# A change to a kernel

A Trainium2 kernel in raw Bass. Each change is traced through the code before it is run; then its result is given, and at the end why.

## The inputs

From the reference program:

~~~python
D_MODEL = 1024
BATCH = 1
SEQ = 1024
DEPTH = 1
EXPAND = 2
D_INNER = EXPAND * D_MODEL
D_CONV = D_INNER // 2
D_RET = D_INNER - D_CONV
RET_HEADS = 4
RET_QK_DIM = 256
RET_V_DIM = D_RET // RET_HEADS
CONV_WIDTH = 31
CHUNK = 128
ROPE_BASE = 10000.0
NORM_EPS = 1e-6
N_IN = 3 * D_CONV + 2 * RET_HEADS * RET_QK_DIM + 2 * D_RET
_first_inputs = first_inputs
_narrow_inputs = first_inputs
CHUNK_2 = 64
D_MIX = D_MODEL
HEAD_DIM = 64
GROUP_W = D_MIX // 4
A_GROUPS = GROUP_W // HEAD_DIM
A_BLOCK = 128
B_HEADS = GROUP_W // HEAD_DIM
B_PREV_CHUNKS = 8
B_BAND = (B_PREV_CHUNKS + 1) * CHUNK_2
REL_CLIP = 128
C_HEADS = GROUP_W // HEAD_DIM
IDX_HEADS = 8
IDX_DIM = 64
TOPK_MAX = 256
Q_BLOCK = 128
T5_BUCKETS = 32
T5_MAX_DIST = 128
N_MEM = 256
M_HEADS = GROUP_W // HEAD_DIM
DEEPNORM_ALPHA = (2 * DEPTH) ** 0.25
DEEPNORM_BETA = (8 * DEPTH) ** -0.25
LN_EPS = 1e-5
D_IN = sum(SPLITS)
_first_inputs_2 = second_inputs
_narrow_inputs_2 = second_inputs
CHUNK_3 = 64
D_FF = 2816
def setup_inputs(seed=0):
    out = dict(first_inputs(seed))
    for name, value in second_inputs(seed + 1).items():
        if name != "x":
            out[name + "_2"] = value
    for name, value in third_inputs(seed + 2).items():
        if name != "x":
            out[name + "_3"] = value
    return out
def setup_inputs(seed=0):
    import zlib
    import numpy as np
    out = dict(_drawn_inputs(seed))
    spreads = {}
    factors = {}
    for name, (base, spread) in spreads.items():
        noise = np.random.default_rng([zlib.crc32(name.encode()), seed]).standard_normal(out[name].shape)
        drawn = base * np.exp(spread * noise) if base else spread * noise
        out[name] = __import__('jax').numpy.asarray(drawn.astype(out[name].dtype))
    for name, factor in factors.items():
        out[name] = (out[name] * factor).astype(out[name].dtype)
    return out
~~~

## The kernel

This version passes the check below. Parts that the changes do not touch are left out, as marked.

~~~python
from contextlib import ExitStack
import numpy as np
import concourse.bass as bass
from concourse import mybir
F32 = mybir.dt.float32
F32R = mybir.dt.float32r
I32 = mybir.dt.int32
ACT = mybir.ActivationFunctionType
ALU = mybir.AluOpType
AXX = mybir.AxisListType.X
P = 128
S = 1024
D = 1024
KT = D // P
TT = S // P
# ... lines 16 to 18 left out
HEADS = 4
RET_DK = 256
# ... lines 21 to 26 left out
FT = D_FF // P
LEVELS = 7
POOL_WINDOWS = (2, 4, 8, 16)
# ... lines 30 to 42 left out
class Count:
    def __init__(self, eng, sem):
        self.eng, self.sem, self.n = eng, sem, 0
    def then(self, ins):
        self.n += 1
        ins.then_inc(self.sem, 1)
        self.eng.wait_ge(self.sem, self.n)
# ... lines 50 to 56 left out
def build(nc, a, out):
    top = ExitStack()
    held = []
    def sem(name):
        held.append(nc.alloc_semaphore(name))
        return held[-1]
# ... lines 63 to 66 left out
    def at(kb, name, shape, dt=F32):
        size = 4 * int(np.prod(shape[1:]))
        assert kb * 1024 + size <= 206 * 1024, (name, kb, size)
        return nc.alloc_sbuf_tensor_at(name, shape, dt, offset=17 * 1024 + int(kb * 1024))
    with top:
        cols = at(0, "cols", [P, N_COLS])
        ident = at(2.5, "ident", [P, P])
# ... lines 74 to 79 left out
        pair = [top.enter_context(nc.psum_tensor(f"pair{i}", [P, 2, HALF], F32)) for i in range(4)]
# ... lines 81 to 115 left out
        with nc.Block() as block:
            @block.sync
            def _(sp):
                sp.dma_start(cols[:], a["cols"]).then_inc(consts_in, 16)
                sp.dma_start(ident[:], a["ident"]).then_inc(consts_in, 16)
# ... lines 121 to 127 left out
            def _(act):
# ... lines 129 to 139 left out
                nc.scalar.activation(rstd[:], ss[:], ACT.Sqrt, bias=eps6[:], scale=1.0 / D).then_inc(std_done, 1)
                act.wait_ge(diag_done, 1)
                for k in range(KT):
# ... lines 143 to 145 left out
                    nc.scalar.activation(u_raw[:, k % 2, :], flat(pair[(3 + k) % 4]), ACT.Identity,
                                         bias=msum[:, k:k + 1], scale=g1[:, k:k + 1]).then_inc(xt_free, 1)
# ... lines 148 to 235 left out
        def products(bank, w, x, k, n_k, first=True, last=True):
# ... lines 237 to 289 left out
        qk = nc.dram_tensor("qk", (2 * KT, P, S), F32, kind="Internal").ap()
# ... lines 291 to 322 left out
        with nc.Block() as block:
# ... lines 324 to 370 left out
            def _(act):
                def high_part(n):
# ... lines 373 to 375 left out
                    nc.scalar.activation(slot_view(w_parts[0], n), slot_view(wt, n), ACT.Copy).then_inc(job_hi, 1)
# ... lines 377 to 380 left out
                for n in range(N_JOBS):
# ... lines 382 to 388 left out
                    elif n < V0:
# ... lines 390 to 395 left out
                        nc.scalar.activation(qk_st[:, 2 * (i % 2) + s, :], flat(pair_of(n)), ACT.Copy,
                                             scale=1.0 if i < KT // 2 else RET_DK ** -0.5).then_inc(evac, 1)
                    elif n < G0:
                        m = n - V0
                        if m % KT == KT - 1:
                            for t in range(TT):
                                act.wait_ge(v_mm, m // KT * TT + t + 1)
                                nc.scalar.activation(v[:, t, m // KT * HALF:(m // KT + 1) * HALF],
                                                     pair[t // 2][:, t % 2, :], ACT.Copy).then_inc(evac, 1)
# ... lines 405 to 419 left out
            def _(dve):
# ... lines 421 to 423 left out
                def half_taps(count):
                    for i, j, n in taps[at_tap[0]:at_tap[0] + count]:
# ... lines 426 to 432 left out
                        if j == 0:
                            nc.vector.tensor_scalar(acc, x, w, cols[:, bcol + i:bcol + i + 1], ALU.mult,
                                                    ALU.add).then_inc(conv_step, 1)
                            continue
                        dst = acc if j < CONV_W - 1 else aT[:, i, PAD + lo:PAD + lo + HALF]
                        nc.vector.scalar_tensor_tensor(dst, x, w, acc, ALU.mult, ALU.add).then_inc(conv_step, 1)
                    at_tap[0] = min(at_tap[0] + count, len(taps))
                def rotate(i):
# ... lines 441 to 453 left out
                    nc.vector.tensor_tensor(x2, x2, rot1[:], ALU.add).then_inc(rot_step, 1)
# ... lines 455 to 472 left out
                        dve.wait_ge(trig_in, 32)
                    if GLU <= n < V0 and n % 2:
                        rotate((n - GLU) // 2)
                    if n:
                        half_taps(6 if is_row(n) else 13 if n % 2 == 0 or n >= G0 else 11 if n < GLU else 3)
                half_taps(len(taps))
# ... lines 479 to 485 stand in the diff
        ret_mask = at(195, "ret_mask", [P, HEADS, P])
        kd = at(197, "kd", [P, HEADS, RET_DK])
        onorm = at(201, "onorm", [P, HEADS, RET_DK])
        dec = at(205, "dec", [P, 2 * HEADS])
# ... lines 490 to 496 stand in the diff
                                                       sem("ot_ok"), sem("gated"))
# ... lines 498 to 605 stand in the diff
                        chain.mark(nc.vector.bn_stats(stat6[:, h, :], o))
                    chain.settle()
                    for h in range(HEADS):
                        chain.mark(nc.vector.bn_aggr(mv[:, h, :], stat6[:, h, :]))
                    chain.settle()
                    chain.then(nc.vector.tensor_tensor(rs[:, 3, :], mv[:, :, 1], dec[:, 0:HEADS], ALU.mult))
                    nc.vector.tensor_tensor(rs[:, 0, :], rs[:, 3, :], dec[:, 0:HEADS], ALU.mult).then_inc(var_ok, 1)
                    if c < TT - 1:
# ... lines 614 to 621 stand in the diff
                    if c:
                        dve.wait_ge(ot_mm, c)
                    for h in range(HEADS):
# ... lines 625 to 630 stand in the diff
                    pool.wait_ge(ot_ok, KT * (c + 1))
                    pool.wait_ge(gate_in, 16 * (c + 1))
                    y = yrT[:, :, c * P:(c + 1) * P]
                    nc.gpsimd.tensor_tensor(y, y, gate_c[:], ALU.mult).then_inc(gated, 1)
        cT = aT[:, :, PAD:]
        ycT = at(85, "ycT", [P, KT, S])
        sq = at(117, "sq", [P, 2, S])
        inv = at(125, "inv", [P, S])
# ... lines 639 to 648 left out
        with nc.Block() as block:
# ... lines 650 to 680 left out
            def _(act):
# ... lines 682 to 687 left out
                nc.scalar.activation(inv[:], flat(pair[3]), ACT.Sqrt, bias=eps6[:]).then_inc(std_ok, 1)
                for k in range(KT):
                    act.wait_ge(scaled_ok, k + 1)
                    nc.scalar.activation(cT[:, k, :], cT[:, k, :], ACT.Silu, bias=col("conv_ln_b", k),
                                         scale=col("conv_ln_g", k)).then_inc(act_ok, 1)
                    act.wait_ge(act_ok, k + 1)
                    nc.scalar.activation(c_hi[:, k, :], cT[:, k, :], ACT.Copy).then_inc(c_hi_ok, 1)
# ... lines 695 to 700 left out
            def _(dve):
# ... lines 702 to 706 left out
                nc.vector.reciprocal(inv[:], inv[:]).then_inc(inv_ok, 1)
                dve.wait_ge(inv_ok, 1)
                for k in range(KT + 1):
                    if k < KT:
                        dve.wait_ge(sq_ok, k + 1)
                        nc.vector.tensor_tensor(cT[:, k, :], cT[:, k, :], inv[:], ALU.mult).then_inc(scaled_ok, 1)
# ... lines 713 to 723 left out
        def project_out(tag, lhs, w_tile, w_order, w_loads, res_src, xt, tmp, small, g_bc, b_bc, g_src, b_src, dst,
# ... lines 725 to 730 left out
            norm_in, norm_sd, h_ok, tr_mm, tr_ok, h_out = (sem(tag + "_var"), sem(tag + "_sd"), sem(tag + "_h"),
# ... lines 732 to 735 left out
            st = small[:, 0:12]
# ... lines 737 to 740 left out
            with nc.Block() as block:
                @block.sync
                def _(sp):
# ... lines 744 to 749 left out
                    for t in range(TT):
# ... lines 751 to 753 left out
                        if t + ring < TT:
                            if hT is not None:
                                sp.wait_ge(tr_mm, t + 1)
# ... lines 757 to 759 left out
                def _(pe):
                    def transposes(t):
# ... lines 762 to 767 left out
                        last.then_inc(tr_mm, 1)
# ... lines 769 to 801 left out
                def evacuate(act, t):
                    act.wait_ge(tr_mm, t + 1)
                    nc.scalar.activation((hT[0] if parts else hT)[:, :, t * P:(t + 1) * P],
                                         flat(pair[2]).rearrange("p (k s) -> p k s", s=P), ACT.Copy).then_inc(tr_ok, 1)
                @block.scalar
                def _(act):
                    for i, (to, src) in enumerate(vecs):
                        act.dma_start(to[:], bcast(src, 0, D)).then_inc(vec_in, 16)
                    if split:
                        act.wait_ge(*early)
                        for n, k in enumerate(w_order):
# ... lines 813 to 815 left out
                            nc.scalar.activation(split["w"][0][:, k, :], w_tile(k), ACT.Copy).then_inc(part_hi, 1)
                            nc.scalar.activation(split["x"][0][:, k, :], split["raw"][:, k, :], ACT.Copy)\
                                .then_inc(part_hi, 1)
                    for t in range(TT):
                        if first_norm:
# ... lines 821 to 823 left out
                            nc.scalar.activation(sd, sq_, ACT.Sqrt, bias=eps6[:], scale=1.0 / D).then_inc(norm_sd, 1)
# ... lines 825 to 831 left out
                def _(dve):
# ... lines 833 to 848 left out
                    for t in range(TT):
# ... lines 850 to 853 left out
                        if first_norm:
# ... lines 855 to 857 left out
                            nc.vector.tensor_tensor(x_, x_, tmp[:], ALU.add).then_inc(res_ok, 1)
# ... lines 859 to 861 left out
                        else:
                            nc.vector.scalar_tensor_tensor(x_, x_, alpha, y_, ALU.mult, ALU.add).then_inc(res_ok, 1)
# ... lines 864 to 869 left out
                        nc.vector.bn_aggr(mv_, st).then_inc(norm_in, 1)
# ... lines 871 to 874 left out
                        nc.vector.scalar_tensor_tensor(x_, x_, rv, b_bc[:], ALU.mult, ALU.add).then_inc(h_ok, 1)
# ... lines 876 to 927 left out
        with nc.Block() as block:
# ... lines 929 to 1010 left out
            def _(act):
                def row_evacuation(step, n):
                    for t in range(TT):
                        j = step * TT + t
                        act.wait_ge(row_mm, j + 1)
                        nc.scalar.activation(row2[:, t, n * NR:(n + 1) * NR], pair[2 + j % 4 // 2][:, j % 2, 0:NR],
                                             ACT.Copy).then_inc(row_ok, 1)
                act.sem_inc(ix_out, 2)
                act.wait_ge(bq_ok, 1)
                for i in range(5):
                    o = chan("iq", i) if i < 4 else chan("ik")
                    act.wait_ge(ix_mm, i + 3)
                    nc.scalar.activation(chT[:, o, :], flat(pair[i % 2]), ACT.Identity, bias=col("b_in_2", o),
                                         scale=0.125 if i < 4 else 1.0).then_inc(ix_out, 1)
# ... lines 1025 to 1032 left out
                for m in range(2):
                    act.wait_ge(memT_mm, m + 1)
                    nc.scalar.activation(memT[:, :, m * P:(m + 1) * P],
                                         flat(pair[m]).rearrange("p (k s) -> p k s", s=P), ACT.Copy).then_inc(memT_ok, 1)
                for i in range(4):
                    act.wait_ge(kv_mm, i + 1)
                    nc.scalar.activation((kmT if i < 2 else vm)[:, i % 2, :], pair[2 + i // 2][:, i % 2, 0:MEM],
                                         ACT.Copy).then_inc(kv_ok, 1)
# ... lines 1041 to 1043 left out
                for name, count, func, scale in groups:
                    for i in range(count):
                        o = chan(name, i)
                        act.wait_ge(p2_mm, n + 3)
                        nc.scalar.activation(chT[:, o, :], flat(pair[n % 2]), func, bias=col("b_in_2", o),
                                             scale=scale).then_inc(p2_out, 1)
                        n += 1
            @block.vector
            def _(dve):
# ... lines 1053 to 1056 left out
                nc.vector.tensor_scalar(iws[:], row2[:, :, R2["iw"][0]:N_R2], float(8 ** -0.5), None,
                                        ALU.mult).then_inc(iws_ok, 1)
                dve.wait_ge(iws_ok, 1)
                for n, (t, g) in enumerate(logits):
# ... lines 1061 to 1066 left out
                    else:
                        dve.wait_ge(acc_ok, n)
                        nc.vector.scalar_tensor_tensor(sc, relu[:, n % 2, 0:w], iws[:, t, g:g + 1], sc, ALU.mult,
                                                       ALU.add).then_inc(acc_ok, 1)
# ... lines 1071 to 1105 left out
        with nc.Block() as block:
# ... lines 1107 to 1118 left out
            def _(dve):
# ... lines 1120 to 1134 left out
                chain.mark(nc.vector.reciprocal(rva, sda))
                chain.settle()
                for t in range(TT):
                    nc.vector.scalar_tensor_tensor(row2[:, t, 0:MEM], row2[:, t, 0:MEM], rva[:, t:t + 1], a_b_bc[:],
                                                   ALU.mult, ALU.add).then_inc(a_v_ok, 1)
                for c in range(2):
                    dve.wait_ge(a_mm, TT * (c + 1))
                    chain.then(nc.vector.tensor_tensor(mixedT[:, c, :], flat(pair[c]), chT[:, chan("a_u", c), :],
                                                       ALU.mult))
                    chain.then(nc.vector.tensor_tensor(mixedT[:, c, :], mixedT[:, c, :], chT[:, chan("a_g", c), :],
# ... lines 1145 to 1153 left out
                            o = pair[c][64 * i:64 * i + 64, t // 4, t % 4 * P:(t % 4 + 1) * P]
                            nc.tensor.matmul(o, ones_row[:, 0:64], a_row[:, g * P:(g + 1) * P], start=True, stop=False)
                            last = nc.tensor.matmul(o, row2[:, t, g * 64:(g + 1) * 64], wsT[:, g, :], start=False,
                                                    stop=True)
                        last.then_inc(a_mm, 1)
        bias_b = [at(200.75, "bias_b0", [P, 2, BAND]), at(45, "bias_b1", [P, 2, BAND])]
# ... lines 1160 to 1166 stand in the diff
            return lambda h: chT[64 * (h % 2):64 * (h % 2) + 64, chan(name, h // 2), :]
        def row_values(name):
            at0 = R2[name][0]
            return lambda kt, h: row2[:, kt, at0 + h * 64:at0 + (h + 1) * 64]
        s_x, pt_x = at(84, "s_x", [P, 4, BAND]), at(5, "pt_x", [P, 4, BAND])
        s_c, pt_c = at(100, "s_c", [P, 4, S]), at(164, "pt_c", [P, 4, S])
        group_m = {"q": chan("mq"), "gate": chan("mg"), "out": 6, "span": lambda t: (0, 2), "bias": None, "mask": None,
                   "keys": lambda h: kmT[64 * (h % 2):64 * (h % 2) + 64, h // 2, :],
                   "v": lambda kt, h: vm[:, kt, h * 64:(h + 1) * 64], "s": s_x, "pt": pt_x}
        group_b = {"q": chan("bq"), "gate": chan("bg"), "out": 2, "span": lambda t: (max(0, t - 4), min(t + 1, 5)),
                   "bias": lambda h, t, w: bias_b[h // 2][:, h % 2, BAND - w:BAND], "mask": lambda t: None,
                   "keys": chan_keys("bk"), "v": row_values("bv"), "s": s_x, "pt": pt_x}
        group_c = {"q": chan("cq"), "gate": chan("cg"), "out": 4, "span": lambda t: (0, t + 1),
                   "bias": lambda h, t, w: t5[:, h, S - w:S],
                   "mask": lambda t: choice[:, SC_AT[t]:SC_AT[t] + (t + 1) * P] if t >= 2 else None,
                   "keys": chan_keys("ck"), "v": row_values("cv"), "s": s_c, "pt": pt_c}
# ... lines 1183 to 1191 left out
                units += [(n, hh, k0, min(4, tiles - k0)) for k0 in range(0, tiles, 4)]
            last_unit.append(len(units))
        units_of = [[u for u in range(len(units)) if units[u][0] == n] for n in range(N_ITEMS)]
        t_bank = [pair[2][:, 0, :], pair[2][:, 1, :]]
        biased = [0]
        for n in range(N_ITEMS):
# ... lines 1198 to 1205 stand in the diff
        def rep_slot(m):
            return pair[3][:, m % 2, P:2 * P]
        with nc.Block() as block:
            @block.sync
            def _(sp):
                for i, b in enumerate(bias_b):
                    sp.dma_start(b[:], a["bias_b"][:, 2 * i:2 * i + 2, :]).then_inc(at_bias, 16)
                sp.dma_start(t5[:], a["bias_c"]).then_inc(at_c, 16)
                sp.wait_ge(mixed_ok, FIRST_C)
# ... lines 1215 to 1217 left out
            def _(pe):
                def scores(n):
                    g, t, p = items[n]
                    first, _ = g["span"](t)
                    if n:
                        if items[n - 1][0]["bias"]:
                            pe.wait_ge(drained, biased[n])
                        else:
                            pe.wait_ge(ex_ok, 2 * n)
                    for c0 in range(0, width(n), HALF):
                        w = min(HALF, width(n) - c0)
                        for hh in range(2):
                            r = 64 * hh
                            last = nc.tensor.matmul(pair[hh][:, c0 // HALF, 0:w],
                                                    chT[r:r + 64, g["q"] + p, t * P:(t + 1) * P],
                                                    g["keys"](2 * p + hh)[:, first * P + c0:first * P + c0 + w],
                                                    start=True, stop=True)
                            if c0 + w == width(n):
                                last.then_inc(sc_mm, 1)
                def transposes(n):
                    for u in units_of[n]:
                        _, hh, k0, count = units[u]
                        pe.wait_ge(ex_ok, 2 * n + hh + 1)
                        if u >= 2:
                            pe.wait_ge(pt_ok, u - 1)
                        for k in range(count):
                            last = nc.tensor.transpose(t_bank[u % 2][:, k * P:(k + 1) * P],
                                                       items[n][0]["s"][:, n % 2 * 2 + hh, (k0 + k) * P:(k0 + k + 1) * P],
                                                       ident[:])
                        last.then_inc(tr_mm, 1)
                def values(n):
                    g, t, p = items[n]
                    first, tiles = g["span"](t)
                    pe.wait_ge(pt_ok, last_unit[n])
                    if n >= 2:
                        pe.wait_ge(mixed_ok, n - 1)
                    for k in range(tiles):
                        for hh in range(2):
                            last = nc.tensor.matmul(o_slot(n)[64 * hh:64 * hh + 64, :], g["v"](first + k, 2 * p + hh),
                                                    g["pt"][:, n % 2 * 2 + hh, k * P:(k + 1) * P],
                                                    start=(k == 0), stop=(k == tiles - 1))
                    pe.wait_ge(rs_ok, n + 1)
                    nc.tensor.transpose(rep_slot(n), sums_rep[:, n % 2, :, :].rearrange("p h d -> p (h d)"),
                                        ident[:]).then_inc(pv_mm, 1)
                pe.wait_ge(corner_ok, 1)
                for n in range(N_ITEMS + 2):
                    if n < N_ITEMS:
                        scores(n)
# ... lines 1266 to 1270 left out
            def _(act):
                def exponent(n, hh):
# ... lines 1273 to 1275 left out
                    if g["bias"] is None and n >= 2:
                        act.wait_ge(tr_mm, last_unit[n - 2])
                    nc.scalar.activation(s_, s_ if g["bias"] else flat(pair[hh])[:, 0:width(n)], ACT.Exp,
                                         bias=nmax[:, n % 2 * 2 + hh:n % 2 * 2 + hh + 1],
                                         accum_out=sums[:, n % 4 * 2 + hh:n % 4 * 2 + hh + 1]).then_inc(ex_ok, 1)
                def copies(n, hh):
                    for u in units_of[n]:
# ... lines 1283 to 1285 left out
                        act.wait_ge(tr_mm, u + 1)
                        if n >= 2:
                            act.wait_ge(pv_mm, n - 1)
                        nc.scalar.activation(items[n][0]["pt"][:, n % 2 * 2 + hh, k0 * P:(k0 + count) * P],
                                             t_bank[u % 2][:, 0:count * P], ACT.Copy).then_inc(pt_ok, 1)
# ... lines 1291 to 1297 left out
            def _(dve):
                def maxima(n, hh):
                    g, t, p = items[n]
                    w, i = width(n), n % 2 * 2 + hh
                    s_, p_, m_ = g["s"][:, i, 0:w], flat(pair[hh])[:, 0:w], mx[:, i:i + 1]
                    dve.wait_ge(sc_mm, 2 * n + hh + 1)
# ... lines 1304 to 1307 left out
                    else:
                        if n >= 2:
                            dve.wait_ge(tr_mm, last_unit[n - 2])
                        bias, mask = g["bias"](2 * p + hh, t, w), g["mask"](t)
                        if mask is None:
                            nc.vector.tensor_tensor_reduce(out=s_, in0=p_, in1=bias, scale=1.0, scalar=LOWEST,
                                                           op0=ALU.add, op1=ALU.max, accum_out=m_).then_inc(maxed, 1)
                            dve.wait_ge(maxed, 2 * n + hh + 1)
                            dve.sem_inc(drained, 1)
                        else:
                            nc.vector.tensor_tensor(s_, p_, bias, ALU.add).then_inc(drained, 1)
                            dve.wait_ge(drained, biased[n] + hh + 1)
                            nc.vector.tensor_tensor_reduce(out=s_, in0=s_, in1=mask, scale=1.0, scalar=LOWEST,
                                                           op0=ALU.add, op1=ALU.max, accum_out=m_).then_inc(maxed, 1)
                    dve.wait_ge(maxed, 2 * n + hh + 1)
                    nc.vector.tensor_scalar(nmax[:, i:i + 1], m_, -1.0, None, ALU.mult).then_inc(sc_max, 1)
                def reciprocals(n):
                    dve.wait_ge(ex_ok, 2 * n + 2)
# ... lines 1326 to 1332 stand in the diff
                    tok = slice(t * P, (t + 1) * P)
                    dve.wait_ge(pv_mm, n + 1)
                    nc.vector.tensor_tensor(gated_rep[:, n % 2, :], rep_slot(n), chT[:, g["gate"] + p, tok],
                                            ALU.mult).then_inc(rep_ok, 1)
                    dve.wait_ge(rep_ok, n + 1)
                    nc.vector.tensor_tensor(mixedT[:, g["out"] + p, tok], o_slot(n), gated_rep[:, n % 2, :],
                                            ALU.mult).then_inc(mixed_ok, 1)
# ... lines 1340 to 1344 left out
                nc.vector.memset(t5[0:64, :, S - 64:S], NEG).then_inc(corner_ok, 1)
                dve.wait_ge(corner_ok, 1)
# ... lines 1347 to 1360 left out
        ALPHA = float(2.0 ** 0.25)
# ... lines 1362 to 1381 left out
        with nc.Block() as block:
# ... lines 1383 to 1402 left out
            def _(act):
                act.sem_inc(p3_out, 2)
                for t in range(TT):
                    act.wait_ge(i_mm, t + 1)
                    nc.scalar.activation(vi[:, t, :], pair[t // 2][:, t % 2, :], ACT.Copy).then_inc(i_out, 1)
                act.wait_ge(lb_dve, 4)
                nc.scalar.activation(lbs[:, 1:3, :], lbs[:, 1:3, :], ACT.Exp).then_inc(lb_act, 1)
                for n, func in ((0, ACT.Copy), (1, ACT.Silu), (2, ACT.Sigmoid), (3, ACT.Silu)):
# ... lines 1411 to 1416 left out
            def _(dve):
                own = Count(dve, lb_dve)
                lb0, lb1 = col("hgrn_lb")[:, 0:4], col("hgrn_lb")[:, 4:8]
                own.then(nc.vector.tensor_tensor(lbs[:, 0, :], lb0, lb1, ALU.max))
                own.then(nc.vector.tensor_tensor(lbs[:, 1, :], lb0, lbs[:, 0, :], ALU.subtract))
                own.then(nc.vector.tensor_tensor(lbs[:, 2, :], lb1, lbs[:, 0, :], ALU.subtract))
                own.then(nc.vector.memset(win[0][:, 0:16], 0.0))
                own.then(nc.vector.memset(win[1][:, 0:16], 0.0))
                dve.wait_ge(lb_act, 1)
                own.then(nc.vector.tensor_tensor(lbs[:, 3, :], lbs[:, 1, :], lbs[:, 2, :], ALU.add))
                own.then(nc.vector.reciprocal(lbs[:, 4, :], lbs[:, 3, :]))
                own.then(nc.vector.tensor_tensor(lbs[:, 5, :], lbs[:, 1, :], lbs[:, 4, :], ALU.mult))
                own.then(nc.vector.tensor_scalar(lbs[:, 6, :], lbs[:, 5, :], -1.0, 1.0, ALU.mult, ALU.add))
# ... lines 1430 to 1465 left out
        with nc.Block() as block:
# ... lines 1467 to 1482 left out
            def _(act):
# ... lines 1484 to 1487 left out
                for g in range(4):
                    act.wait_ge(pool_mm, g + 1)
                    nc.scalar.activation(y3T[:, g, :], flat(pair[g]), ACT.Copy, scale=col("pool_scale", g)).then_inc(pool_ok, 1)
# ... lines 1491 to 1497 left out
        with nc.Block() as block:
# ... lines 1499 to 1548 left out
            def _(act):
                def rows(n):
                    h, kind = items[n]
                    if kind == "end":
                        act.wait_ge(lv_mm, upto(n, has_mm))
                        nc.scalar.activation(kd_rows[:, h, :], flat(pair[n % 4]), ACT.Copy).then_inc(rows_ok, 1)
                for n in range(len(items) + 2):
                    if n < len(items):
                        h, kind = items[n]
                        e = dec_e[:, n % 2, :]
                        if has_diff(kind):
# ... lines 1560 to 1562 left out
                            nc.scalar.activation(e, e, ACT.Exp, scale=-1.0).then_inc(exp_ok, 1)
# ... lines 1564 to 1606 left out
        with nc.Block() as block:
# ... lines 1608 to 1642 left out
            def _(act):
                b = p3[:, FT3:FT3 + HEADS, :].rearrange("p h (c s) -> p h c s", s=P)
                nc.scalar.activation(elast[:], b[:, :, :, P - 1], ACT.Exp).then_inc(el_ok, 1)
                for c in range(TT):
# ... lines 1647 to 1654 left out
                    nc.scalar.activation(sd3, ms3, ACT.Sqrt, bias=eps6[:], scale=1.0 / P).then_inc(sd3_ok, 1)
            @block.vector
            def _(dve):
# ... lines 1658 to 1667 left out
                for c in range(TT):
                    if c < TT - 1:
                        dve.wait_ge(st3_mm, c + 1)
                        dve.wait_ge(o3_mm, c + 1)
                        for h in range(HEADS):
                            nc.vector.scalar_tensor_tensor(state3[:, h, :], state3[:, h, :], elast[:, h, c:c + 1],
                                                           pair[1][:, 0, h * P:(h + 1) * P], ALU.mult,
                                                           ALU.add).then_inc(st3_ok, 1)
# ... lines 1676 to 1703 left out
        with nc.Block() as block:
# ... lines 1705 to 1720 left out
            def _(act):
                w0, b0 = COL["conv_w_3"][0], COL["conv_b_3"][0]
                act.sem_inc(gelu_ok, 1)
                with act.Fori(0, FT // 2) as i:
                    for j in range(4):
                        act.wait_ge(up_mm, i * 4 + (j + 3))
                        act.wait_ge(g_ok, i * 2 + (j // 2 + 1))
                        nc.scalar.activation(ua[:, j, :], flat(pair[j]), ACT.Identity,
                                             bias=cols[:, bass.ds(i * 4 + (b0 + j), 1)],
                                             scale=cols[:, bass.ds(i * 4 + (w0 + 4 * FT + j), 1)]).then_inc(lin_ok, 1)
# ... lines 1731 to 1735 left out
            def _(dve):
# ... lines 1737 to 1739 left out
                with dve.Fori(0, FT // 2) as i:
                    for j in range(4):
                        dve.wait_ge(lin_ok, i * 4 + (j + 1))
                        nc.vector.scalar_tensor_tensor(ua[:, j, 1:], flat(pair[j])[:, 0:S - 1],
                                                       cols[:, bass.ds(i * 4 + (w0 + 2 * FT + j), 1)], ua[:, j, 1:],
                                                       ALU.mult, ALU.add).then_inc(cv_step, 1)
                        dve.wait_ge(cv_step, i * 4 + (j + 1))
                        nc.vector.scalar_tensor_tensor(ua[:, j, 2:], flat(pair[j])[:, 0:S - 2],
                                                       cols[:, bass.ds(i * 4 + (w0 + j), 1)], ua[:, j, 2:],
                                                       ALU.mult, ALU.add).then_inc(up_free, 1)
# ... lines 1750 to 1768 left out
        with nc.Block() as block:
# ... lines 1770 to 1789 left out
            def _(act):
                act.dma_start(lg_d[:], bcast(a["ln2_g"], 0, D)).then_inc(dn_vec, 16)
                act.dma_start(lb_d[:], bcast(a["ln2_b"], 0, D)).then_inc(dn_vec, 16)
                def high_parts(g, i):
                    for s in range(2):
                        act.wait_ge(dn_w[s], i * 16 + (g * FT // 2 + 1) * 16)
                        act.wait_ge(dn_used, i * 2 + (g * FT + s + 1))
                        nc.scalar.activation(dn_parts[0][:, s, :, :], wt[:, s, :, :], ACT.Copy).then_inc(dn_hi_ok, 1)
                        nc.scalar.activation(g_parts[0][:, s, :], gT[:, bass.ds(i * 2 + s, 1), g * HALF:(g + 1) * HALF]
                                             .rearrange("p o s -> p (o s)"), ACT.Copy).then_inc(dn_hi_ok, 1)
# ... lines 1800 to 1855 left out
            def _(dve):
                chain = Count(dve, dn_own)
                for g in range(2):
                    tiles = range(g * NG, (g + 1) * NG)
                    dve.wait_ge(xd_in[g], 16 * NG)
                    for t in tiles:
                        dve.wait_ge(dn_mm, t + 1)
                        nc.vector.scalar_tensor_tensor(xd[:, t, :], xd[:, t, :], ALPHA, flat(pair[t % NG]), ALU.mult,
                                                       ALU.add).then_inc(dn_res, 1)
# ... lines 1865 to 1898 left out
def shape_constants():
# ... lines 1900 to 1903 left out
    gamma = 1.0 - 2.0 ** (-5.0 - head)
    i = np.arange(P)
    mask = np.where(i[None, None, :] >= i[:, None, None], gamma[None, :, None] ** -(i[:, None, None] + 1.0), 0.0)
# ... lines 1907 to 1914 left out
    inv = np.stack([1.0 / np.minimum(np.arange(1, 17), w) for w in POOL_WINDOWS]).astype(f)
# ... lines 1916 to 1976 left out
~~~

## The check

Each version is built for the chip and then run in the instruction-level simulator with its race detector on. The run must end, and the outputs must be finite and agree with the reference within bounds. A version can fail by a data race, a semaphore race, a deadlock, NaN or inf, wrong values, a read of memory that it has not written, or a refusal by the build. The simulator fills memory that was never written with NaN and refuses most reads of bytes that still belong to an earlier tile.

## Change 1, to the kernel above

~~~diff
--- before.py
+++ after.py
@@ -479,7 +479,7 @@
                 dve.wait_ge(conv_step, len(taps))
                 dve.wait_ge(rot_step, 6 * KT)
         yrT = at(20, "yrT", [P, KT, S])
-        qk_c = at(85, "qk_c", [P, 2, 2 * KT, P])
+        qk_c = at(85, "qk_c", [P, 3, 2 * KT, P])
         gate_c = at(181, "gate_c", [P, KT, P])
         state = at(185, "state", [P, HEADS, 2, RET_DK])
         scT = at(193, "scT", [P, HEADS, P])
@@ -490,7 +490,7 @@
         stat6 = at(205.125, "stat6", [P, HEADS, 6])
         mv = at(205.25, "mv", [P, HEADS, 2])
         rs = at(205.375, "rs", [P, 4, HEADS])
-        qk_in = [sem(f"qk_in{s}") for s in range(2)]
+        qk_in = [sem(f"qk_in{s}") for s in range(3)]
         ret_in, gate_in, sc_mm, sc_ok = sem("ret_in"), sem("gate_in"), sem("sc_mm"), sem("sc_ok")
         kt_mm, kd_ok, o_mm, st_mm, st_ok = sem("kt_mm"), sem("kd_ok"), sem("o_mm"), sem("st_mm"), sem("st_ok")
         var_ok, rstd_ok, on_ok, ot_mm, ot_ok, gated = (sem("var_ok"), sem("rstd_ok"), sem("on_ok"), sem("ot_mm"),
@@ -498,108 +498,134 @@
         ret_dve = sem("ret_dve")
         pw_w = [sem(f"pw_w{s}") for s in range(2)]
         gamma = [1.0 - 2.0 ** (-5.0 - h) for h in range(HEADS)]
+        st_bank = [pair[1][:, 1, :], pair[3][:, 0, :], pair[3][:, 1, :]]
         with nc.Block() as block:
             @block.sync
             def _(sp):
-                sp.dma_start(qk_c[:, 0, :, :], qk[:, :, 0:P].rearrange("k p s -> p k s")).then_inc(qk_in[0], 16)
+                def chunk(c):
+                    sp.dma_start(qk_c[:, c % 3, :, :], qk[:, :, c * P:(c + 1) * P].rearrange("k p s -> p k s"))\
+                        .then_inc(qk_in[c % 3], 16)
+                chunk(0)
                 sp.dma_start(ret_mask[:], a["ret_mask"]).then_inc(ret_in, 16)
                 sp.dma_start(dec[:], a["qk_dec"]).then_inc(ret_in, 16)
+                chunk(1)
+                chunk(2)
                 for c in range(TT):
-                    if c >= 2:
-                        sp.wait_ge(o_mm, c - 1)
-                    if c:
-                        sp.dma_start(qk_c[:, c % 2, :, :], qk[:, :, c * P:(c + 1) * P].rearrange("k p s -> p k s"))\
-                            .then_inc(qk_in[c % 2], 16)
                     if c:
                         sp.wait_ge(gated, c)
                     sp.dma_start(gate_c[:], gates[KT:2 * KT, :, c * P:(c + 1) * P].rearrange("k p s -> p k s"))\
                         .then_inc(gate_in, 16)
+                    if c + 3 < TT:
+                        sp.wait_ge(o_mm, c + 1)
+                        chunk(c + 3)
                     if c == 1:
                         first_tiles(sp, a["conv_pw"], 0, pw_w)
             @block.tensor
             def _(pe):
+                def keys(c):
+                    pe.wait_ge(qk_in[c % 3], 16 * (c // 3 + 1))
+                    if c == 1:
+                        pe.wait_ge(kd_ok, HEADS)
+                    if c >= 2:
+                        pe.wait_ge(ot_ok, KT * (c - 1))
+                    for j in range(KT):
+                        last = nc.tensor.transpose(pair[0][:, j // 4, j % 4 * P:(j % 4 + 1) * P],
+                                                   qk_c[:, c % 3, KT + j, :], ident[:])
+                    last.then_inc(kt_mm, 1)
+                def scores(c):
+                    pe.wait_ge(qk_in[c % 3], 16 * (c // 3 + 1))
+                    if c:
+                        pe.wait_ge(sc_ok, c)
+                    for h in range(HEADS):
+                        for d in range(2):
+                            last = nc.tensor.matmul(pair[1][:, 0, h * P:(h + 1) * P], qk_c[:, c % 3, KT + 2 * h + d, :],
+                                                    qk_c[:, c % 3, 2 * h + d, :], start=(d == 0), stop=(d == 1))
+                    last.then_inc(sc_mm, 1)
+                def outputs(c):
+                    def o(h):
+                        return pair[2][:, h // 2, h % 2 * RET_DK:(h % 2 + 1) * RET_DK]
+                    for h in range(HEADS if c else 0):
+                        if h % 2 == 0:
+                            pe.wait_ge(on_ok, HEADS * (c - 1) + h + 2)
+                        pe.wait_ge(st_ok, HEADS * (c - 1) + h + 1)
+                        for d in range(2):
+                            nc.tensor.matmul(o(h), qk_c[:, c % 3, 2 * h + d, :], state[:, h, d, :], start=(d == 0 and h % 2 == 0),
+                                             stop=False)
+                    pe.wait_ge(sc_ok, c + 1)
+                    for h in range(HEADS):
+                        last = nc.tensor.matmul(o(h), scT[:, h, :], v[:, c, h * RET_DK:(h + 1) * RET_DK],
+                                                start=(c == 0 and h % 2 == 0), stop=(h % 2 == 1))
+                    last.then_inc(o_mm, 1)
+                def states(c):
+                    pe.wait_ge(kd_ok, HEADS * (c + 1))
+                    for h in range(HEADS):
+                        if HEADS * c + h >= 3:
+                            pe.wait_ge(st_ok, HEADS * c + h - 2)
+                        for d in range(2):
+                            last = nc.tensor.matmul(st_bank[(HEADS * c + h) % 3][:, d * RET_DK:(d + 1) * RET_DK],
+                                                    kd[:, h, d * P:(d + 1) * P], v[:, c, h * RET_DK:(h + 1) * RET_DK],
+                                                    start=True, stop=True)
+                        last.then_inc(st_mm, 1)
                 def transposes(c):
                     pe.wait_ge(on_ok, HEADS * (c + 1))
-                    if c:
+                    if c + 1 < TT - 1:
+                        pe.wait_ge(kd_ok, HEADS * (c + 2))
+                    else:
                         pe.wait_ge(ot_ok, KT * c)
                     for j in range(KT):
                         last = nc.tensor.transpose(pair[0][:, j // 4, j % 4 * P:(j % 4 + 1) * P],
                                                    onorm[:, j // 2, j % 2 * P:(j % 2 + 1) * P], ident[:])
                     last.then_inc(ot_mm, 1)
+                keys(0)
+                scores(0)
                 for c in range(TT):
-                    pe.wait_ge(qk_in[c % 2], 16 * (c // 2 + 1))
-                    if c:
-                        pe.wait_ge(st_ok, HEADS * c)
-                    for h in range(HEADS):
-                        for d in range(2):
-                            last = nc.tensor.matmul(pair[3][:, 0, h * P:(h + 1) * P], qk_c[:, c % 2, KT + 2 * h + d, :],
-                                                    qk_c[:, c % 2, 2 * h + d, :], start=(d == 0), stop=(d == 1))
-                    last.then_inc(sc_mm, 1)
-                    if c < TT - 1:
-                        if c:
-                            pe.wait_ge(kd_ok, HEADS * c)
-                        for j in range(KT):
-                            last = nc.tensor.transpose(pair[1][:, j // 4, j % 4 * P:(j % 4 + 1) * P],
-                                                       qk_c[:, c % 2, KT + j, :], ident[:])
-                        last.then_inc(kt_mm, 1)
+                    outputs(c)
                     if c:
                         transposes(c - 1)
-                    pe.wait_ge(sc_ok, c + 1)
-                    if c:
-                        pe.wait_ge(on_ok, HEADS * c)
-                    for h in range(HEADS):
-                        vc = v[:, c, h * RET_DK:(h + 1) * RET_DK]
-                        o = pair[2][:, h // 2, h % 2 * RET_DK:(h % 2 + 1) * RET_DK]
-                        last = nc.tensor.matmul(o, scT[:, h, :], vc, start=True, stop=(c == 0))
-                        if c:
-                            for d in range(2):
-                                last = nc.tensor.matmul(o, qk_c[:, c % 2, 2 * h + d, :], state[:, h, d, :],
-                                                        start=False, stop=(d == 1))
-                    last.then_inc(o_mm, 1)
                     if c < TT - 1:
-                        pe.wait_ge(kd_ok, HEADS * (c + 1))
-                        for h in range(HEADS):
-                            if h or c:
-                                pe.wait_ge(st_ok, HEADS * c + h)
-                            for d in range(2):
-                                last = nc.tensor.matmul(pair[3][:, 1, d * RET_DK:(d + 1) * RET_DK],
-                                                        kd[:, h, d * P:(d + 1) * P], v[:, c, h * RET_DK:(h + 1) * RET_DK],
-                                                        start=True, stop=True)
-                            last.then_inc(st_mm, 1)
+                        states(c)
+                        scores(c + 1)
+                        if c + 1 < TT - 1:
+                            keys(c + 1)
                 transposes(TT - 1)
             @block.scalar
             def _(act):
                 act.wait_ge(ret_in, 32)
-                def gains(c):
+                def gains(c, js):
                     act.wait_ge(ot_mm, c + 1)
-                    for j in range(KT):
+                    for j in js:
                         nc.scalar.activation(yrT[:, j, c * P:(c + 1) * P], pair[0][:, j // 4, j % 4 * P:(j % 4 + 1) * P],
                                              ACT.Identity, bias=col("ret_gn_b", j), scale=col("ret_gn_g", j))\
                             .then_inc(ot_ok, 1)
+                def decays(c):
+                    act.wait_ge(kt_mm, c + 1)
+                    for h in range(HEADS):
+                        nc.scalar.activation(kd[:, h, :], pair[0][:, h // 2, h % 2 * RET_DK:(h % 2 + 1) * RET_DK],
+                                             ACT.Copy, scale=dec[:, HEADS + h:HEADS + h + 1]).then_inc(kd_ok, 1)
+                decays(0)
                 for c in range(TT):
-                    if c < TT - 1:
-                        act.wait_ge(kt_mm, c + 1)
-                        if c:
-                            act.wait_ge(st_mm, HEADS * c)
-                        for h in range(HEADS):
-                            nc.scalar.activation(kd[:, h, :], pair[1][:, h // 2, h % 2 * RET_DK:(h % 2 + 1) * RET_DK],
-                                                 ACT.Copy, scale=dec[:, HEADS + h:HEADS + h + 1]).then_inc(kd_ok, 1)
                     if c:
-                        gains(c - 1)
+                        gains(c - 1, range(0, KT // 2))
                     act.wait_ge(var_ok, c + 1)
                     nc.scalar.activation(rs[:, 1, :], rs[:, 0, :], ACT.Sqrt, bias=eps6[:]).then_inc(rstd_ok, 1)
-                gains(TT - 1)
+                    if c:
+                        gains(c - 1, range(KT // 2, KT))
+                    if c + 1 < TT - 1:
+                        decays(c + 1)
+                gains(TT - 1, range(KT))
             @block.vector
             def _(dve):
                 chain = Count(dve, ret_dve)
-                dve.wait_ge(ret_in, 32)
-                chain.then(nc.vector.memset(state[:], 0.0))
-                for c in range(TT):
+                def mask(c):
                     dve.wait_ge(sc_mm, c + 1)
                     if c:
                         dve.wait_ge(o_mm, c)
-                    nc.vector.tensor_tensor(scT[:].rearrange("p h s -> p (h s)"), pair[3][:, 0, :],
+                    nc.vector.tensor_tensor(scT[:].rearrange("p h s -> p (h s)"), pair[1][:, 0, :],
                                             ret_mask[:].rearrange("p h s -> p (h s)"), ALU.mult).then_inc(sc_ok, 1)
+                dve.wait_ge(ret_in, 32)
+                chain.then(nc.vector.memset(state[:], 0.0))
+                mask(0)
+                for c in range(TT):
                     dve.wait_ge(o_mm, c + 1)
                     for h in range(HEADS):
                         o = pair[2][:, h // 2, h % 2 * RET_DK:(h % 2 + 1) * RET_DK]
@@ -614,8 +640,8 @@
                         for h in range(HEADS):
                             dve.wait_ge(st_mm, HEADS * c + h + 1)
                             st = state[:, h, :, :].rearrange("p d n -> p (d n)")
-                            nc.vector.scalar_tensor_tensor(st, st, float(gamma[h] ** P), pair[3][:, 1, :], ALU.mult,
-                                                           ALU.add).then_inc(st_ok, 1)
+                            nc.vector.scalar_tensor_tensor(st, st, float(gamma[h] ** P), st_bank[(HEADS * c + h) % 3],
+                                                           ALU.mult, ALU.add).then_inc(st_ok, 1)
                     dve.wait_ge(rstd_ok, c + 1)
                     chain.then(nc.vector.reciprocal(rs[:, 2, :], rs[:, 1, :]))
                     chain.then(nc.vector.tensor_tensor(rs[:, 2, :], rs[:, 2, :], dec[:, 0:HEADS], ALU.mult))
@@ -625,6 +651,8 @@
                         o = pair[2][:, h // 2, h % 2 * RET_DK:(h % 2 + 1) * RET_DK]
                         nc.vector.tensor_scalar(onorm[:, h, :], o, mv[:, h, 0:1], rs[:, 2, h:h + 1], ALU.subtract,
                                                 ALU.mult).then_inc(on_ok, 1)
+                    if c + 1 < TT:
+                        mask(c + 1)
             @block.gpsimd
             def _(pool):
                 for c in range(TT):
@@ -1160,7 +1188,7 @@
         t5 = at(148, "t5", [P, HEADS, S])
         w_o2 = at(116, "w_o2", [P, KT, D])
         small_x = at(94, "small_x", [P, 32])
-        nmax, sums, mx = small_x[:, 0:4], small_x[:, 4:12], small_x[:, 12:16]
+        nmax, sums, mx, rsum = small_x[:, 0:4], small_x[:, 4:12], small_x[:, 12:16], small_x[:, 16:24]
         sums_rep = at(95, "sums_rep", [P, 2, 2, 64])
         gated_rep = at(96, "gated_rep", [P, 2, P])
         def chan_keys(name):
@@ -1198,8 +1226,8 @@
             biased.append(biased[-1] + (2 if items[n][0]["bias"] else 0))
         at_bias, at_c, sc_mm, drained, maxed, sc_max, ex_ok = (sem("at_" + x) for x in (
             "bias", "t5", "sc", "drained", "maxed", "max", "exp"))
-        tr_mm, pt_ok, pv_mm, rs_ok, rep_ok, mixed_ok, corner_ok = (sem("at_" + x) for x in (
-            "tr", "pt", "pv", "rs", "rep", "mixed", "corner"))
+        tr_mm, pt_ok, pv_mm, inv_sums, rs_ok, rep_ok, mixed_ok, corner_ok = (sem("at_" + x) for x in (
+            "tr", "pt", "pv", "inv", "rs", "rep", "mixed", "corner"))
         wo2_early = sem("wo2_early")
         def o_slot(m):
             return pair[3][:, m % 2, 0:P]
@@ -1326,7 +1354,9 @@
                     if n >= 2:
                         dve.wait_ge(pv_mm, n - 1)
                     at0 = n % 4 * 2
-                    nc.vector.reciprocal(sums_rep[:, n % 2, :, :], sums[:, at0:at0 + 2].rearrange(
+                    nc.vector.reciprocal(rsum[:, at0:at0 + 2], sums[:, at0:at0 + 2]).then_inc(inv_sums, 1)
+                    dve.wait_ge(inv_sums, n + 1)
+                    nc.vector.tensor_copy(sums_rep[:, n % 2, :, :], rsum[:, at0:at0 + 2].rearrange(
                         "p (h o) -> p h o", o=1).broadcast_to([P, 2, 64])).then_inc(rs_ok, 1)
                 def mix(n):
                     g, t, p = items[n]
~~~

### Trace

1. The diff, in order.
- `qk_c` grows from 2 to 3 slots at 85 KB; `qk_in` gets a third semaphore.
- `st_bank` names three banks: pair[1] bank 1, pair[3] banks 0 and 1.
- SP: chunk loads run three ahead, gated by `o_mm`.
- PE: reordered into `keys`, `scores`, `outputs`, `states`, `transposes`. Key transposes move to pair[0], scores to pair[1] bank 0. State products enter pair[2] before the score product, with one start per bank.
- ACT: `decays` reads pair[0] and loses its `st_mm` wait; `gains` is split in halves.
- DVE: `mask` moves to the tail of the previous trip; the state update reads `st_bank`.
- Attention: new `rsum` (small_x 16:24), semaphore `inv_sums`, and reciprocal then broadcast copy.

2. Space for `qk_c`. One slot is 16*128*4 = 8 KB, so the tile covers 85 to 109 KB instead of 85 to 101. The printed tiles of this phase are `yrT` (20 to 52) and those from 181 up, none of which meet 101 to 109. The places of `v` and of the tiles `first_tiles` fills are left out, so no overlap can be shown from the printed lines.

3. Chunk loads. Slot c%3 is read by `keys(c)`, `scores(c)` and `outputs(c)`. Chunk c+3 overwrites it after `sp.wait_ge(o_mm, c + 1)`. Does `o_mm` cover the key transposes? `keys(c)` is issued in trip c-1, before `outputs(c)`, and the Trainium skill's TensorE page says matmuls start and complete in program order, so it does. Counts: chunks 1, 4, 7 use `qk_in[1]`, and `scores(7)` waits 16*(7//3+1) = 48. Only one load per slot is in flight, as chunk c+3 is issued after PE passed chunk c's wait. No shared-increment race results.

4. SP progress. At c=1 SP stops on `gated` 1, needing `ot_ok` 8, so ACT's second half of `gains(0)`, after `var_ok` 2, after `o_mm` 2, which needs only chunk 1. Generally trip c of SP waits for work using chunk c at most, while chunks through c+2 are already issued. The first tiles at c=1 merely start later. Nothing here blocks.

5. PSUM bits in `outputs`. A head output is 256 fp32, so two heads share a 2 KiB bank. For c=1, h=0,d=0 has start and clears the whole bank's bits; h=0,d=1 adds on columns 0:256. h=1,d=0 has start False: does it add to the old chunk? Its columns 256:512 had their bits cleared and untouched, so it overwrites; d=1 adds. Then `scT` products add with start False. For c=0, `start=(c == 0 and h % 2 == 0)` gives h=0 start, h=1 overwrite on clear bits. Stop falls on the odd head, last in the bank. The PSUM page's rule of a single `first_mm` for groups on disjoint columns is met exactly.

6. Reuse of pair[2]. `outputs(c)` writes bank 0 after `on_ok` 4(c-1)+2 and bank 1 after 4(c-1)+4. At c=1, value 2 means DVE normalised heads 0 and 1, with all `bn_stats` earlier in its FIFO. DVE's remaining reads are heads 2 and 3, in bank 1. No bank conflict.

7. State. `outputs(c)` head h waits `st_ok` 4(c-1)+h+1, the update of that head. The update in trip c waits `st_mm` 4c+h+1, issued after `outputs(c)`, so the read precedes the overwrite. For the ring, product m=4c+h waits `st_ok` m-2; bank m%3 was last used by m-3, whose update makes the count m-2. At m=3: wait 1, right. At m=27 (c=6,h=3): wait 25, update 24. Scores hold pair[1] bank 0, a different bank.

8. `kd` lost `act.wait_ge(st_mm, HEADS * c)`. Can `decays(c+1)` overwrite `kd` while `states(c)` reads it? `decays(c+1)` waits `kt_mm` c+2, incremented by the last transpose of `keys(c+1)`, which follows `states(c)` in PE order. In-order completion makes the state products finished by then. The removed wait is carried by this one.

9. pair[0] alternates keys and output transposes.
- `keys(1)` waits `kd_ok` 4: decays(0) has read keys(0).
- `transposes(0)` waits `kd_ok` 8: decays(1) has read keys(1).
- `keys(2)` waits `ot_ok` 8: gains(0) is over.
- Middle: `keys(5)` waits `ot_ok` 32, gains 0 to 3; the last writer was transposes(3).
- `transposes(5)` waits `kd_ok` 28, decays(6), the last.
- `transposes(6)` has no keys before it and waits `ot_ok` 48; `transposes(7)` waits 56.
Every overwrite of the bank has its reader's count.

10. Cycle check over PE, ACT, DVE. Trip 0: keys, scores, mask(0), outputs give `o_mm` 1; `states(0)` needs decays(0), done at once; h=3 needs `st_ok` 1, which DVE reaches after its statistics. ACT then passes `var_ok` 1, does the root, and decays(1) waits `kt_mm` 2 from `keys(1)`, whose `kd_ok` 4 holds. DVE normalises chunk 0, then mask(1) with `sc_mm` 2. Trip 4: `outputs(4)` needs mask(4); `transposes(3)` needs `kd_ok` 20 from decays(4) in ACT trip 3, after `keys(4)` in PE trip 3. ACT's `gains(3)` first half needs `ot_mm` 4, then `var_ok` 5. `keys(5)` needs the second half, which needs only `var_ok` 5, already after `o_mm` 5. Trip 7: no states, DVE's normalisation waits `ot_mm` 7 from `transposes(6)`, then `transposes(7)` sees `on_ok` 32. No cycle.

11. Scores and masks. `scores(c+1)` overwrites pair[1] bank 0 after `sc_ok` c+1, mask(c)'s read. mask(c+1) overwrites `scT` after `o_mm` c+1. DVE's sequence is unchanged, since mask(c+1) only moved across the trip boundary. `onorm` keeps `ot_mm` c. `dec` and `ret_mask` are guarded by `ret_in` 32 on both engines.

12. Attention. `rsum` is columns 16:24 of a 32-wide tile, beyond `mx` (12:16). The reciprocal writes two columns, `inv_sums` reaches n+1, then the copy reads them: the same-engine read is fenced, which the Vector page demands. Both operands are SBUF fp32 and the broadcast shape [P,2,64] matches the output. Overwriting `sums_rep` keeps its `pv_mm` n-1 wait; `rs_ok` rides on the copy. PE still reads the finished tile.

13. Semaphores rise by two. The chip has 256; the total in use, and any release in the lines left out, cannot be formed.

14. Weighing. Every new access printed is matched by a count. The riskiest is ACT's overwrite of `kd` without `st_mm`, closed by `act.wait_ge(kt_mm, c + 1)` together with `states(c)` preceding `keys(c + 1)` on PE. What remains open is the unseen tenant of 101 to 109 KB and the semaphore total. The forecast is that the version passes.

Verdict before the run: it passes the check (chance of passing: 85 in 100).

### Result

The version passed the check. It also gave the right result on a Trainium2 chip.

## Why change 1 passed

A near version failed with a data race:

~~~text
PsumBankConflict: PSUM bank conflict (core 0): PE WRITE(pair0) and the earlier Activation READ(pair0) both use PSUM bank 1, partitions 0-31, and nothing orders them: the earlier instruction is Activation instruction #240 and engine PE is only synchronized with Activation instructions through #236.
Prior Instruction I-5614 : ACT Activation out=[dt.float32@yrT_5001_set+7808:[[8192, 128], [1, 128]]] in=[dt.float32@pair0_set+896:[[1024, 128], [1, 128]], dt.float32@cols_49_set+55:[[518, 128], [1, 1]], dt.float32@cols_49_set+47:[[518, 128], [1, 1]], 0] func=ActivationFunctionType.Identity  update:S[ot_ok]++1
[cut]
~~~

From that version to this one:

~~~diff
--- before.py
+++ after.py
@@ -525,4 +525,6 @@
                 def keys(c):
                     pe.wait_ge(qk_in[c % 3], 16 * (c // 3 + 1))
+                    if c == 1:
+                        pe.wait_ge(kd_ok, HEADS)
                     if c >= 2:
                         pe.wait_ge(ot_ok, KT * (c - 1))
@@ -567,6 +569,6 @@
                 def transposes(c):
                     pe.wait_ge(on_ok, HEADS * (c + 1))
-                    if c < TT - 1:
-                        pe.wait_ge(kd_ok, HEADS * (c + 2 if c + 2 < TT else TT - 1))
+                    if c + 1 < TT - 1:
+                        pe.wait_ge(kd_ok, HEADS * (c + 2))
                     else:
                         pe.wait_ge(ot_ok, KT * c)
~~~

The place that could most easily break is pair[0], which now holds both the key transposes and the output transposes. ACT reads the latter in two halves, with `rs`'s root between them.

In the passing version `transposes(6)` takes the else branch, since c + 1 = 7 is not below TT - 1 = 7. It waits `pe.wait_ge(ot_ok, KT * c)`, 48, which is all of `gains(0)` to `gains(5)`.

The near version waited `kd_ok` 28 there. That count is met by `decays(6)`, which ACT issues in trip 5, before `gains(5)`. The other wait, `on_ok` 28, reaches back through `rstd_ok` 7 only to ACT's root in trip 6, after the first half of `gains(5)`.

The message matches: `yrT` offset 7808 = 7*1024 + 5*128 is j = 7 of chunk 5, and `pair0` + 896 is j = 7 in bank 1. PE is synchronized through #236, likely that root, and #240 is the fourth read of the second half. The PE writer is not named, but after `transposes(5)` only `transposes(6)` and `transposes(7)` write pair[0] in this block, and `transposes(7)` waits `ot_ok` 56 in both versions, so it is `transposes(6)`.

For c up to 5, `kd_ok` 4(c+2) does suffice, because `decays(c + 1)` follows both halves of `gains(c - 1)` on ACT.

The PSUM page gives the rule: engines must be ordered by bank and quadrant. The message applies it.

The trace in hindsight. The forecast was right. Step 9 decided it: "`transposes(6)` has no keys before it and waits `ot_ok` 48" is exactly the count that the near version lacked. Step 14 named a different access, `kd` without `st_mm`, as the riskiest; its closing argument holds, but the near run broke in pair[0].

Only step 13's "The chip has 256" is loose, since 256 is the count per NeuronCore. Steps 2 and 13 rested on left-out lines, the tenants of 101 to 109 KB and the semaphore total; the passing check and the right result on the chip settle both for this version. The near version on a chip: not run.

To carry over. When one PSUM bank pair alternates between two producers and its reader is split around other work, check for the last trips, where one producer stops, that the overwriting engine waits on the count of the bank's latest reader rather than on an earlier one's.
